# A change to a kernel

A Trainium2 kernel in raw Bass. Each change is traced through the code before it is run; then its result is given, and at the end why.

## The inputs

From the reference program:

~~~python
D_MODEL = 2048
BATCH = 1
SEQ = 256
DEPTH = 1
MIX_WIDTH = D_MODEL
DIFF_WIDTH = MIX_WIDTH // 2
MLA_WIDTH = MIX_WIDTH - DIFF_WIDTH
DH_DIFF = 64
DV_DIFF = 2 * DH_DIFF
H_DIFF = DIFF_WIDTH // DV_DIFF
QK_NOPE = 128
QK_ROPE = 64
QK_HEAD = QK_NOPE + QK_ROPE
V_MLA = 128
H_MLA = MLA_WIDTH // V_MLA
Q_LORA = 512
KV_LORA = 256
ROPE_THETA = 10000.0
D_FF = ((8 * D_MODEL + 3 * 256 - 1) // (3 * 256)) * 256
REL_BUCKETS = 32
REL_MAX_DIST = 128
Q_BLOCK = 128
EPS = 1e-6
Q_DIFF_COLS = H_DIFF * 2 * DH_DIFF
K_DIFF_COLS = H_DIFF * 2 * DH_DIFF
V_DIFF_COLS = H_DIFF * DV_DIFF
IN_COLS = Q_DIFF_COLS + K_DIFF_COLS + V_DIFF_COLS + Q_LORA + KV_LORA + QK_ROPE
CONV_WIDTH = D_MODEL // 2
CONV_K = 3
HEAD_DIM = 128
ATTN_WIDTH = D_MODEL // 2
N_HEADS = ATTN_WIDTH // HEAD_DIM
D_FF_2 = 4 * D_MODEL
BLOCK_Q = 128
SPLIT_SIZES = (CONV_WIDTH, CONV_WIDTH, CONV_WIDTH,
               ATTN_WIDTH, ATTN_WIDTH, ATTN_WIDTH,
               N_HEADS, D_MODEL, D_MODEL)
def setup_inputs(seed=0):
    out = dict(first_inputs(seed))
    for name, value in second_inputs(seed + 1).items():
        if name != "x":
            out[name + "_2"] = value
    return out
def setup_inputs(seed=0):
    import zlib
    import numpy as np
    out = dict(_drawn_inputs(seed))
    spreads = {}
    factors = {'g_norm1': 8.0,
     'g_q_diff': 8.0,
     'g_k_diff': 8.0,
     'lambda_vecs': 8.0,
     'g_subln': 8.0,
     'g_q_a': 8.0,
     'g_kv_a': 8.0,
     'g_q_mla': 8.0,
     'g_k_mla': 8.0,
     'g_norm2': 6.931,
     'g_mix_2': 3.077,
     'b_gate_2': 8.0,
     'g_mlp_2': 15.387,
     'g_final_2': 7.314,
     'b_f_2': 4.275}
    for name, (base, spread) in spreads.items():
        noise = np.random.default_rng([zlib.crc32(name.encode()), seed]).standard_normal(out[name].shape)
        drawn = base * np.exp(spread * noise) if base else spread * noise
        out[name] = __import__('jax').numpy.asarray(drawn.astype(out[name].dtype))
    for name, factor in factors.items():
        out[name] = (out[name] * factor).astype(out[name].dtype)
    return out
~~~

## The kernel

This version passes the check below. Parts that the changes do not touch are left out, as marked.

~~~python
import concourse.bass as bass
from concourse import mybir
from contextlib import ExitStack, contextmanager
import math
import numpy as np
F32 = mybir.dt.float32
F32R = mybir.dt.float32r
ACT = mybir.ActivationFunctionType
ALU = mybir.AluOpType
AX = mybir.AxisListType
P = 128
S = 256
TT = S // P
D = 2048
DC = D // P
NW = 512
UC = 2
DU = 2
RAW = 4
SPL = 4
AHEAD = 3
H = 8
# ... lines 23 to 25 left out
Q_LORA, KV_LORA, ROPE, NOPE = 512, 256, 64, 128
QKH = NOPE + ROPE
LAM0 = 0.8 - 0.6 * math.exp(0.0)
# ... lines 29 to 36 left out
ROWS1 = {}
ROWS2 = {}
for _rows, _names in ((ROWS1, (("c", 16), ("g1", 16), ("g2", 16), ("gqa", 4), ("gkva", 2), ("sh1", 16), ("sc1", 16),
# ... lines 40 to 42 left out
    for _n, _k in _names:
        _rows[_n] = (_at, _k)
# ... lines 45 to 54 stand in the diff
LOADS_A = [k for k, c in enumerate(ORDER) if c == "a"]
assert len(LOADS_A) == 4 * NADA
PARTS = ("sh1", "sc1", "gt1", "sh2", "sc2", "gt2")
# ... lines 58 to 63 stand in the diff
        return [LOADS_A.index(k) for j in after if v % DU == 0 and 0 <= j < len(LOADS_W) - 1
# ... lines 65 to 72 stand in the diff
        self.i = None
# ... lines 74 to 85 left out
        before = dict(self.n)
# ... lines 87 to 93 left out
def build(nc, A, out, scr_bias, scr_x):
    ctx = ExitStack()
    with ctx:
        def sb(name, shape, dt=F32, c=ctx):
            return c.enter_context(nc.sbuf_tensor(name, shape, dt))
        def sem(name):
            return ctx.enter_context(nc.semaphore(name))
        sb("to_line", [P, 96])
# ... lines 102 to 107 stand in the diff
            actT_hi = sb("actT_hi", [P, DC, S], F32R, c1)
            actT_lo = sb("actT_lo", [P, DC, S], F32R, c1)
# ... lines 110 to 116 left out
        x_res = sb("x_res", [P, TT, D])
# ... lines 118 to 120 left out
        stg, sq = work[:, 0, :], work[:, 1, :]
# ... lines 122 to 130 left out
        cols1 = sb("cols1", [P, P])
        cols2 = sb("cols2", [P, P])
        mcol = sb("mcol", [P, len(PARTS), DC])
        part = sb("part", [P, NW])
# ... lines 135 to 137 left out
        gsub = sb("gsub", [P, P])
# ... lines 139 to 145 left out
        sspe = sb("sspe", [P, TT])
        kpe = sb("kpe", [P, TT, ROPE])
# ... lines 148 to 165 left out
        mirror = att[:, 0:P]
# ... lines 167 to 178 left out
        biasW = wide[:, :, :].rearrange("p t n -> p (t n)")[:, 0:H * 384]
        biasE = biasW.rearrange("p (h m) -> p h m", h=H)
        grow = v_tok[:, :, :].rearrange("p t n -> p (t n)")
        acc = [ctx.enter_context(nc.psum_tensor(f"acc{i}", [P, TT, NW], F32)) for i in range(3)]
        bank = [ctx.enter_context(nc.psum_tensor(f"bank{i}", [P, NW], F32)) for i in range(2)]
# ... lines 184 to 188 left out
        acc_free = [sem(f"acc_free{i}") for i in range(3)]
        bank_full = [sem(f"bank_full{i}") for i in range(2)]
        bank_free = [sem(f"bank_free{i}") for i in range(2)]
# ... lines 192 to 209 left out
        dch = sem("dch")
# ... lines 211 to 214 left out
        gain_in = sem("gain_in")
        x_in = sem("x_in")
        part_ready = sem("part_ready")
        mod_ready = sem("mod_ready")
        brow_ready = sem("brow_ready")
# ... lines 220 to 222 left out
        c_ready = sem("c_ready")
# ... lines 224 to 230 stand in the diff
        xg_ready = sem("xg_ready")
# ... lines 232 to 245 left out
        facc_done = sem("facc_done")
# ... lines 247 to 257 stand in the diff
                todo.append(("lat0N",))
# ... lines 259 to 266 left out
            todo += {17: [("qb", 0)], 18: [("qbN", 0)], 19: [("qb", 1)], 20: [("qbT", 0), ("qbN", 1)],
                     21: [("qb", 2)], 22: [("qbT", 1), ("qbN", 2)], 23: [("qb", 3)],
                     24: [("qbT", 2), ("qbN", 3)]}.get(w, [])
            todo += {25: [("qbT", 3), ("kvb", 0), ("kvbN", 0), ("kvb", 1)], 26: [("kvbT", 0), ("kvbN", 1)],
# ... lines 271 to 278 stand in the diff
            order = (("haE", 1), ("ha", 0)) if exp_lag else (("ha", 0), ("haE", 0))
            for s, lag in (("hT", 3), ("ho", 4), ("haW", 1 + exp_lag)) + order:
                if u >= lag and (u - lag) % 2 == 0 and (u - lag) // 2 < H:
                    todo.append((s, (u - lag) // 2))
            return todo
# ... lines 284 to 287 left out
        def _(sp):
            n = [0]
            def load(view, i=None, per=0, width=NW, kind="w"):
# ... lines 291 to 306 left out
            def ada(i=None, per=0):
                a = LOADS_A.index(n[0])
                r, col = a % 4 * 4 * P, ADA[a // 4] * NW
                load(A["w_ada"][r:r + 4 * P, bass.ds(col if i is None else i * NW + col, NW)]
                     .rearrange("(k p) n -> p k n", p=P), i, per, kind="a")
            def group(w, row, rows_, col, width=NW, i=None, per=0):
                for r in range(row, row + rows_, 4 * P):
                    load(w[r:r + 4 * P, bass.ds(col, width)].rearrange("(k p) n -> p k n", p=P), i, per, width)
            def loop(count, per, body):
                start = n[0]
                with sp.Fori(0, count) as i:
                    body(i)
                assert n[0] - start == per and per % RAW == 0
                n[0] += (count - 1) * per
            def pairs(w, row, rows_):
                per = rows_ // (4 * P) * 2
                def body(i):
                    for g in range(2):
                        group(w, row, rows_, i * (2 * NW) + g * NW, i=i, per=per)
                loop(D // (2 * NW), per, body)
            sp.dma_start(cst[:, :], A["consts"][:, 0:C_END]).then_inc(cst_in, 16)
# ... lines 328 to 337 stand in the diff
            for g in range(4):
                group(A["w_q_b"], 0, Q_LORA, g * 2 * QKH, width=2 * QKH)
# ... lines 340 to 395 left out
        def _(pe):
# ... lines 397 to 404 left out
            def taken(fill):
                pe.wait_ge(bank_free[fill[0]], fill[1])
# ... lines 407 to 432 left out
            def part_columns(n_):
                pe.wait_ge(part_ready, L.value("groups", 4 * (n_ + 1), 4))
                b, _ = wait_bank()
                for j in range(4):
                    ins = pe.matmul(bank[b][:, j:j + 1], part[:, j * P:(j + 1) * P], ones[:, 0:1], start=True, stop=True)
                ins.then_inc(bank_full[b], 1)
            def part_row(n_):
                pe.wait_ge(mod_ready, L.value("groups", n_ + 1))
                b, _ = wait_bank()
# ... lines 442 to 446 left out
                ins.then_inc(bank_full[b], 1)
            stages = {}
            def run(todo):
                for s in todo:
                    if s[0] in stages:
# ... lines 452 to 459 stand in the diff
                for j in range(n):
                    ins = pe.transpose(bank[b][:, j * P:(j + 1) * P], src_of(j), ident)
                ins.then_inc(bank_full[b], 1)
                return b, m
            def normT():
                pe.wait_ge(diag_ready, L.next("diag"))
                for k in range(0, DC, 2):
                    b, _ = wait_bank()
# ... lines 468 to 472 left out
                    ins.then_inc(bank_full[b], 1)
# ... lines 474 to 480 left out
            def normed_ready():
                base = L.n.get("tmp", 0)
                L.n["tmp"] = base + DC // 2
                return lambda j: pe.wait_ge(tmp_used, base + j + 1)
            def loop(count, per, body):
                with pe.Fori(0, count) as i:
                    with L.turns(i, count, per):
                        body(i)
            pe.wait_ge(cst_in, 16)
            def cols_of(a, n):
                pe.wait_ge((rows_in, rows2_in)[a], 16 * len((ROWS1, ROWS2)[a]))
                b, _ = wait_bank()
                pe.transpose(bank[b][:, 0:n], rows[0:n, a, :], ident[0:n, 0:n]).then_inc(bank_full[b], 1)
            cols_of(0, NROW1)
            pe.wait_ge(hot_in, 48)
            b, _ = wait_bank()
# ... lines 497 to 530 stand in the diff
                    turn(lambda j: stg[:, (j % 2) * NW + (k + j // 2) * P:(j % 2) * NW + (k + j // 2 + 1) * P], 4)
                    L.next("tmp")
            def qkvT(kind, g):
                pe.wait_ge(stg_ready, L.next("stg"))
                w_ = QKH if kind == "q" else P
                fills[kind, g, 0] = turn(lambda j: stg[:, (2 * (j % 2) + j // 2) * w_:(2 * (j % 2) + j // 2) * w_ + P], 4)
                fills[kind, g, 1] = turn(lambda j: pst[:, j, :], 2)
# ... lines 538 to 540 left out
            def lgt_wait():
                m = L.n.get(("acc", 2), 0)
                L.next(("acc", 2))
# ... lines 544 to 554 stand in the diff
# ... lines 555 to 557 left out
            def dc(h):
# ... lines 559 to 564 left out
                ins.then_inc(bank_full[b], 1)
# ... lines 566 to 580 left out
            def ho(h, v):
                taken(fills["p", h])
                b, m = wait_bank()
                for k in range(TT):
                    ins = pe.matmul(bank[b][:, 0:S], v[:, k, h * P:(h + 1) * P], attT[:, k, :], start=(k == 0),
# ... lines 586 to 600 stand in the diff
                p, pair = w % 2, KV_PAIR[w - 24]
                m = L.n[("acc", pair)]
                L.next(("acc", pair))
                pe.wait_ge(acc_free[pair], m)
# ... lines 605 to 607 left out
                for c in range(2):
                    for t in range(TT):
                        for s, (x, wt) in enumerate(((0, w_hi), (0, w_lo), (1, w_hi))):
                            ins = pe.matmul(acc[pair][:, t, :], MIXT[x][:, 12 + c, t * P:(t + 1) * P],
                                            wt[:, (u0 + c) % SPL, p * NW:(p + 1) * NW], start=c == 0 and s == 0,
# ... lines 613 to 619 stand in the diff
                    taken(fills["out", h + j])
# ... lines 621 to 627 stand in the diff
                    at = {0: lambda: run(heads_at(16)), 1: lambda: [run(heads_at(17)), part_row(16)],
                          2: lambda: run(heads_at(18))}
                group(g % 2, MIXT, 8, k0=8, at=at, ready=(lambda j: outputs_taken(H + UC * j)) if g == 0 else None)
            normT()
            ready = normed_ready()
# ... lines 633 to 775 left out
        def _(act):
            L = Ledger()
            def link(ins):
                ins.then_inc(ach, 1)
                act.wait_ge(ach, L.next("ach"))
            def split():
# ... lines 782 to 787 left out
                if u >= SPL:
                    act.wait_ge(unit_used, L.value("split", u - SPL + 1))
                act.activation(w_hi[:, u % SPL, :], raw[:, ld % RAW, (u % DU) * 1024:(u % DU + 1) * 1024], ACT.Copy) \
                    .then_inc(hi_ready, 1)
            stages = {}
            def run(todo):
                for s in todo:
                    if s[0] in stages:
                        stages[s[0]](*s[1:])
            def unit(todo=()):
# ... lines 798 to 804 stand in the diff
                    if at and j in at:
                        at[j]()
            def sum_ready(ago=0):
                act.wait_ge(unit_used, L.value("unit", L.n["unit"] - ago))
            def next_bank():
# ... lines 810 to 812 left out
                act.wait_ge(bank_full[b], m // 2 + 1 if L.i is None else m // 2 + 1 + L.i * (L.per["bank"] // 2))
                return b
            def skip_banks(n):
                L.n["bank"] = L.n.get("bank", 0) + n
            def bank_to(dst, n=NW, shape=None):
                b = next_bank()
                src = bank[b][:, 0:n]
                if shape:
                    src = src.rearrange("p (k s) -> p k s", k=shape)
                act.activation(dst, src, ACT.Copy).then_inc(bank_free[b], 1)
# ... lines 823 to 857 left out
            def x_sums():
                before_sums()
                junk = work[:, :, :].rearrange("p a n -> p (a n)")
                link(act.activation(junk, x_res[:, 0, :], ACT.Square, accum_out=ss[:, 0:1]))
                act.activation(junk, x_res[:, 1, :], ACT.Square, accum_out=ss[:, 1:2]).then_inc(ss_ready, 1)
            def square(dst, src):
                act.activation(dst, src, ACT.Square).then_inc(sq_ready, 1)
            def loop(count, per, body):
                with act.Fori(0, count) as i:
                    with L.turns(i, count, per):
                        body(i)
            b_ada = lambda name: A["b_ada"][0, PARTS.index(name) * D:(PARTS.index(name) + 1) * D]
            for name, src in (("gqa", A["g_q_a"][0, :]), ("gkva", A["g_kv_a"][0, :]), ("sh1", b_ada("sh1")),
# ... lines 871 to 893 stand in the diff
                    bank_to(dst[:, 4 * (g % 2):4 * (g % 2) + 4, t * P:(t + 1) * P], shape=4)
            def v_out(g, p):
                sum_ready()
                act.activation(v_tok[:, :, (g % 2) * NW:(g % 2 + 1) * NW], acc[p][:, :, :], ACT.Copy) \
                    .then_inc(acc_free[p], 1)
            def v2_out(g, p):
                sum_ready()
                for t in range(TT):
# ... lines 902 to 937 stand in the diff
                a = acc[KV_PAIR[g]][:, :, :].rearrange("p t (h n) -> p t h n", h=2)
# ... lines 939 to 943 left out
            def qkvT(nope, rope_, g):
                bank_to(nope[:, 2 * g:2 * g + 2, :].rearrange("p h s -> p (h s)"))
                bank_to(rope_[:, g, :], S)
            def daE(h):
                act.wait_ge(nmx_ready, L.next("nmx"))
                for j in range(4):
                    ins = act.activation(probs[:, j, :], probs[:, j, :], ACT.Exp, bias=nmx[:, j:j + 1],
                                         accum_out=rs[:, j:j + 1])
# ... lines 952 to 954 left out
            def dc(h):
# ... lines 956 to 961 left out
            def haE(h):
                act.wait_ge(nmx_ready, L.next("nmx"))
                for t in range(TT):
# ... lines 965 to 980 stand in the diff
                          2: lambda: run(heads_at(18))}
# ... lines 982 to 985 left out
            act.wait_ge(mod_ready, 16)
            for k in range(DC // 2):
                scaled(k, mcol[:, 4, :], mcol[:, 3, :])
            def silu_gate(first=False):
# ... lines 990 to 992 left out
                act.activation(sq, acc[0][:, :, :].rearrange("p t n -> p (t n)"), ACT.Silu).then_inc(act_ready, 1)
# ... lines 994 to 1025 left out
            def see_banks(n):
                for _ in range(n):
                    next_bank()
# ... lines 1029 to 1117 left out
        def _(pool):
            made = {"r": 0, "c": 0}
            def link(ins):
                made["c"] += 1
                ins.then_inc(pch, 1)
                pool.wait_ge(pch, made["c"])
# ... lines 1124 to 1134 left out
            pool.dma_start(mirror, A["consts"][:, C_END:C_END + P]).then_inc(hot_in, 16)
# ... lines 1136 to 1140 left out
            for name, src in (("sc2", b_ada("sc2")), ("gt1", b_ada("gt1")), ("gt2", b_ada("gt2")),
# ... lines 1142 to 1144 left out
                pool.dma_start(rows[at_:at_ + k, 1, :], src.rearrange("(k p) -> k p", p=P)).then_inc(rows2_in, 16)
# ... lines 1146 to 1163 stand in the diff
            pool.wait_ge(o_ready, H)
            pool.dma_start(x_res[:, :, :], A["x"][0, :, :].rearrange("(t p) n -> p t n", p=P)).then_inc(xb_in, 16)
# ... lines 1166 to 1168 left out
            pool.dma_start(scr_x, x_res[:, :, :].rearrange("p t n -> p (t n)")).then_inc(x_saved, 16)
# ... lines 1170 to 1172 left out
            pool.dma_start(x_res[:, :, :].rearrange("p t n -> p (t n)"), scr_x).then_inc(xb_in, 16)
# ... lines 1174 to 1177 left out
        def _(dve):
            L = Ledger()
            def link(ins):
                ins.then_inc(dch, 1)
                dve.wait_ge(dch, L.next("dch"))
            def split():
# ... lines 1184 to 1187 left out
                dve.wait_ge(hi_ready, L.next("split"))
                dve.tensor_tensor(w_lo[:, u % SPL, :], raw[:, ld % RAW, (u % DU) * 1024:(u % DU + 1) * 1024],
                                  w_hi[:, u % SPL, :].bitcast(F32), ALU.subtract).then_inc(lo_ready, 1)
            stages = {}
            def run(todo):
                for s in todo:
                    if s[0] in stages:
                        stages[s[0]](*s[1:])
            def unit(todo=()):
                split()
# ... lines 1198 to 1204 stand in the diff
                for c in range(4):
                    k = 4 * (a % 4) + c
                    src = raw[:, ld % RAW, c * NW:(c + 1) * NW]
# ... lines 1208 to 1215 left out
                dve.wait_ge(part_ready, L.value("groups", a + 1, 4))
            def part_sums(a):
# ... lines 1218 to 1243 left out
            def units(n, at=None):
                for j in range(n):
                    unit()
                    if at and j in at:
                        at[j]()
# ... lines 1249 to 1258 left out
            def see_banks(n):
                for _ in range(n):
                    next_bank()
# ... lines 1262 to 1265 left out
            def split_tmp(hi, lo):
# ... lines 1267 to 1272 left out
                dve.tensor_tensor(lo, src, hi.bitcast(F32), ALU.subtract).then_inc(tmp_used, 1)
# ... lines 1274 to 1276 left out
            def inv_rms():
                r = L.next("rstd")
                dve.wait_ge(rstd_ready, r)
                return rstd[:, r % 2, :]
            def inv_rms_used():
                dve.sem_inc(rstd_used, 1)
            ACTT, MIXT = (actT_hi, actT_lo), (mixT_hi, mixT_lo)
            def x_inv_rms():
                dve.wait_ge(xg_summed, L.n["xg"])
                dve.tensor_reduce(ss[:, 0:TT], ssx[:, :, :], AX.X, ALU.add).then_inc(ss_ready, 1)
                return inv_rms()
# ... lines 1288 to 1300 stand in the diff
                for k in (4 * g, 4 * g + 2):
# ... lines 1302 to 1322 left out
            def loop(count, per, body):
                with dve.Fori(0, count) as i:
                    with L.turns(i, count, per):
                        body(i)
            b = next_bank()
            link(dve.tensor_copy(cols1[:, 0:NROW1], bank[b][:, 0:NROW1]))
            dve.sem_inc(bank_free[b], 1)
            dve.sem_inc(col_ready, 1)
            b = next_bank()
# ... lines 1332 to 1345 stand in the diff
            dve.wait_ge(lam_in, 16)
# ... lines 1347 to 1371 stand in the diff
                                       r[:, 0:16].unsqueeze(2).broadcast_to([P, 16, 64]), ALU.mult))
                free(p)
                inv_rms_used()
                g_ = (gq, gk)[g // 2][:, :].unsqueeze(1).broadcast_to([P, 16, 64])
# ... lines 1376 to 1389 stand in the diff
                    ins = dve.tensor_scalar(stg[:, t * NW:t * NW + width], acc[p][:, t, 0:width], r[:, t:t + 1], None,
# ... lines 1391 to 1394 left out
                inv_rms_used()
# ... lines 1396 to 1402 stand in the diff
                          lambda v: v.rearrange("p (t d) -> p t d", t=TT)))
            def latT(nch):
                for k in range(0, nch, 2):
                    split_tmp_to(MIXT, (8 if nch == 4 else 12) + k)
            def qb(g):
                dve.wait_ge(sq_ready, L.next("sq"))
# ... lines 1409 to 1415 stand in the diff
                    ins = dve.tensor_tensor(s4[:, 2 * t:2 * t + 2, :],
                                            acc[p][:, t, 0:2 * QKH].rearrange("p (h d) -> p h d", d=QKH),
# ... lines 1418 to 1427 left out
            def kvb(g):
                dve.wait_ge(sq_ready, L.next("sq"))
                link(dve.tensor_reduce(ss[:, 0:4], sq[:, 0:4 * P].rearrange("p (a d) -> p a d", d=P), AX.X, ALU.add))
                dve.tensor_tensor(ss[:, 0:4].rearrange("p (t h) -> p t h", t=TT),
                                  ss[:, 0:4].rearrange("p (t h) -> p t h", t=TT),
                                  sspe[:, :].unsqueeze(2).broadcast_to([P, TT, 2]), ALU.add).then_inc(ss_ready, 1)
            def kvbN(g):
# ... lines 1435 to 1446 left out
                dve.wait_ge(stg_ready, L.next("stg"))
# ... lines 1448 to 1454 stand in the diff
                for t in range(TT):
# ... lines 1456 to 1495 left out
            def haW(h):
                dve.wait_ge(p_ready, L.next("p"))
                free(2)
# ... lines 1499 to 1514 stand in the diff
                    link(dve.tensor_copy(wide[:, :, n_ * NW:(n_ + 1) * NW], acc[p][:, :, :]))
# ... lines 1516 to 1804 left out
~~~

## The check

Each version is built for the chip and then run in the instruction-level simulator with its race detector on. The run must end, and the outputs must be finite and agree with the reference within bounds. A version can fail by a data race, a semaphore race, a deadlock, NaN or inf, wrong values, a read of memory that it has not written, or a refusal by the build. The simulator fills memory that was never written with NaN and refuses most reads of bytes that still belong to an earlier tile. The race detector takes semaphore waits and drains, with what follows from them, as order. Queue order serves between TensorE's matmuls and transposes, except in the row-tile case below; on another engine it does not order a compute instruction's write after an earlier compute instruction's read, whatever the distance. It also counts as data races, when nothing orders them, two engines on one PSUM bank and 32-partition quadrant, reads included; two matmuls from different row tiles of one tiling mode into one bank and quadrant; and two Pool instructions in which different Q7 cores both read or both write the same 16 partitions, the cores being counted from each operand's start partition. A wait on an engine's compute instruction covers its earlier compute instructions. Most reads of SBUF or PSUM bytes last written under another tensor's name are refused, padding included.

## Change 1, to the kernel above

~~~diff
--- before.py
+++ after.py
@@ -45,10 +45,11 @@
         _at += _k
 NROW1 = sum(k for _, k in ROWS1.values())
 NROW2 = sum(k for _, k in ROWS2.values())
-KV_PAIR = (0, 1, 2, 1)
+KV_PAIR = (1, 0, 2, 0)
 C_ID, C_TRI, C_COS, C_SIN, C_MASK, C_END = 0, 128, 256, 320, 384, 512
-ORDER = "a" * 32
-ORDER += "wa" * 48 + "w" * 6
+GAPS = [2, 2, 2] + [3, 3, 2] * 2 + [2] * 6 + [1] * 36 + [0] * 3
+ORDER = "a" * 10 + "".join("w" + "a" * g for g in GAPS)
+assert len(GAPS) == 54 and sum(GAPS) == 80 - 10
 ORDER += "w" * 8 + ("w" + "wa" * 4 + "w" * 7) * 4 + "w" * 12 * 6 + "w" * 4
 ORDER += "w" * (24 + 24 + 16 + 32 + 16 + 16 * 8)
 LOADS_W = [k for k, c in enumerate(ORDER) if c == "w"]
@@ -58,6 +59,8 @@
 ADA = [4 * j + g for g in range(4) for j in (0, 1)] + [4 * j + g for g in range(4) for j in (3, 4)]
 ADA += [4 * j + g for j in (2, 5) for g in range(4)]
 GT2 = 5 * D // NW
+def on_pe(a):
+    return a < 32 or (a < 80 and a % 2 == 0)
 def modulation(u):
     def products(v):
         after = [0, 1] if v == 0 else [v // DU + 1]
@@ -65,8 +68,14 @@
                 for k in range(LOADS_W[j] + 1, LOADS_W[j + 1])]
     events = [("row", a // 4) for a in products(u - 2) if a % 4 == 3 and ADA[a // 4] >= GT2] if u >= 2 else []
     if u >= 1:
-        events += [("columns", a // 4) for a in products(u - 1) if a % 4 == 3]
-    return events + [("part", a) for a in products(u)]
+        events += [("columns", a // 4) for a in products(u - 1)[-1:] if a % 4 == 3]
+    for a in products(u):
+        if a % 4 == 0 and a - 1 in products(u):
+            events.append(("columns", a // 4 - 1))
+        events.append(("part", a))
+    return events
+def banks_of(u):
+    return len([1 for what, n_ in modulation(u) if what != "part" or on_pe(n_)])
 class Ledger:
     def __init__(self):
         self.n = {}
@@ -102,6 +111,8 @@
         raw = sb("raw", [P, RAW, DU * UC * NW])
         w_hi = sb("w_hi", [P, SPL, UC * NW], F32R)
         w_lo = sb("w_lo", [P, SPL, UC * NW], F32R)
+        with ExitStack() as c1:
+            xT = sb("xT", [P, DC, S], F32, c1)
         mixT_hi = sb("mixT_hi", [P, DC, S], F32R)
         mixT_lo = sb("mixT_lo", [P, DC, S], F32R)
         with ExitStack() as c1:
@@ -224,7 +235,6 @@
         col_ready = sem("col_ready")
         lam_in = sem("lam_in")
         lam_exp = sem("lam_exp")
-        pe_row = sem("pe_row")
         xb_in = sem("xb_in")
         gt_in = sem("gt_in")
         gt_used = sem("gt_used")
@@ -247,11 +257,16 @@
         const_set = sem("const_set")
         lam_sum = sem("lam_sum")
         conv_ready = sem("conv_ready")
+        h_scaled = sem("h_scaled")
+        h_ready = sem("h_ready")
         r_kept = sem("r_kept")
         y_ready = sem("y_ready")
         y_out = sem("y_out")
-        def window(w):
-            todo = []
+        def window(v):
+            todo = {-5: [("qk", 0)], -4: [("qkN", 0)], -3: [("qk", 2), ("qkT", 0)], -2: [("qkN", 2)],
+                    -1: [("qkT", 2), ("v", 4)], 7: [("qk", 1)], 8: [("qkN", 1)], 10: [("qkT", 1)], 15: [("qk", 3)],
+                    16: [("qkN", 3)], 18: [("qkT", 3)], 23: [("v", 5)]}.get(v, [])
+            w = v - 24
             if w == 7:
                 todo.append(("lat0",))
             if w == 8:
@@ -271,8 +286,8 @@
                      27: [("kvbT", 1), ("kvb", 2)], 28: [("kvbN", 2), ("kvb", 3)],
                      29: [("kvbT", 2), ("kvbN", 3)], 30: [("kvbT", 3)]}.get(w, [])
             for s, lag in (("dd", 8), ("dcN", 6), ("dc", 5), ("db", 4), ("daW", 2), ("da", 1), ("daE", 1)):
-                if w >= lag and (w - lag) % 3 == 0 and (w - lag) // 3 < H:
-                    todo.append((s, (w - lag) // 3))
+                if v >= lag and (v - lag) % 6 == 0 and (v - lag) // 6 < H:
+                    todo.append((s, (v - lag) // 6))
             return todo
         def heads_at(u, exp_lag=0):
             todo = []
@@ -328,10 +343,12 @@
             for name, src in (("c", A["c"][0, :]), ("g1", A["g_norm1"][0, :]), ("g2", A["g_norm2"][0, :])):
                 at_, k = ROWS1[name]
                 sp.dma_start(rows[at_:at_ + k, 0, :], src.rearrange("(k p) -> k p", p=P)).then_inc(rows_in, 16)
-            for _ in range(8):
+            for _ in range(10):
                 ada()
-            loop(3, 8, lambda i: [ada(i, 8) for _ in range(8)])
-            for g in range(6):
+            for q in range(4):
+                for g in (0, 2, 4):
+                    group(A["w_in"], q * 4 * P, 4 * P, g * NW)
+            for g in (1, 3, 5):
                 group(A["w_in"], 0, D, g * NW)
             group(A["w_in"], 0, D, LAT)
             group(A["w_in"], 0, D, LAT + NW, width=KV_LORA + ROPE)
@@ -452,8 +469,8 @@
                         stages[s[0]](*s[1:])
             def modulate():
                 for what, n_ in modulation(L.n["unit"] - 1):
-                    if what != "part":
-                        {"columns": part_columns, "row": part_row}[what](n_)
+                    if what != "part" or on_pe(n_):
+                        {"part": part_sums, "columns": part_columns, "row": part_row}[what](n_)
             ACTT, MIXT = (actT_hi, actT_lo), (mixT_hi, mixT_lo)
             def turn(src_of, n):
                 b, m = wait_bank()
@@ -497,34 +514,27 @@
             pe.matmul(bank[b][0:H, :], relb[:, :], hot, start=True, stop=True).then_inc(bank_full[b], 1)
             pe.wait_ge(c_ready, 1)
             pe.wait_ge(const_set, 3)
-            def shift_scale(half_):
-                def body(i):
-                    for n_ in (4 * half_, 4 * half_ + 1):
-                        for r in range(4):
-                            part_sums(4 * n_ + r)
-                        part_columns(n_)
-                loop(2, {"groups": 2, "load": 8, "bank": 10}, body)
-            shift_scale(0)
+            def four_parts(n_):
+                for r in range(4):
+                    part_sums(4 * n_ + r)
+                part_columns(n_)
+            four_parts(0)
+            pe.wait_ge(x_in, 16)
+            normT()
+            four_parts(1)
             cols_of(1, NROW2)
             pe.wait_ge(bias_in, 16)
-            for n_ in range(3):
-                pe.wait_ge(brow_ready, n_ + 1)
-                for j in range(2):
-                    ins = pe.matmul(acc[2][:, j, :], mirror, biasW[:, (2 * n_ + j) * NW:(2 * n_ + j + 1) * NW],
-                                    start=True, stop=True)
-                ins.then_inc(pe_row, 1)
-            shift_scale(1)
-            pe.wait_ge(x_in, 16)
-            normT()
-            ready = normed_ready()
+            for n_ in range(6):
+                b, _ = wait_bank()
+                pe.matmul(bank[b][:, :], mirror, biasW[:, n_ * NW:(n_ + 1) * NW], start=True, stop=True) \
+                    .then_inc(bank_full[b], 1)
+            part_sums(8)
+            part_sums(9)
             fills = {}
             def qkT(g):
                 pe.wait_ge(stg_ready, L.next("stg"))
                 for t in range(TT):
                     fills["qk", g, t] = turn(lambda j: stg[:, t * NW + j * P:t * NW + (j + 1) * P], 4)
-            for g in range(6):
-                group(g % 2, ACTT, DC, at={2: (lambda g=g: qkT(g - 1))} if 1 <= g <= 4 else None,
-                      ready=ready if g == 0 else None)
             def latT(nch):
                 pe.wait_ge(stg_ready, L.next("stg"))
                 for k in range(0, nch, 2):
@@ -544,11 +554,12 @@
                 if m:
                     pe.wait_ge(acc_free[2], m)
             def da(h):
-                if h == 0:
-                    for f in [f for k, f in fills.items() if k[0] == "qk"]:
-                        taken(f)
-                    for p in range(2):
-                        pe.wait_ge(acc_free[p], 3)
+                if h in (0, 4):
+                    for g in (h // 4, h // 4 + 2):
+                        for t in range(TT):
+                            taken(fills["qk", g, t])
+                if h == 4:
+                    pe.wait_ge(acc_free[0], 3)
                 lgt_wait()
                 for c in range(2):
                     for t in range(TT):
@@ -586,15 +597,23 @@
                                     stop=(k == 1))
                 ins.then_inc(bank_full[b], 1)
                 fills["out", H + h] = (b, m)
-            stages.update({"lat0T": lambda: latT(4), "lat1T": lambda: latT(2), "qbT": lambda g: qkvT("q", g),
+            stages.update({"qkT": qkT, "lat0T": lambda: latT(4), "lat1T": lambda: latT(2), "qbT": lambda g: qkvT("q", g),
                            "kvbT": lambda g: qkvT("k", g), "da": da, "db": attwT, "dc": dc, "dd": dd,
                            "ha": ha, "hT": attwT, "ho": lambda h: ho(h, v_mla)})
+            for u in range(24):
+                q, p, j = u // 6, u % 6 // 2, u % 2
+                if u % 6 == 0:
+                    pe.wait_ge(h_ready, q + 1)
+                unit(p, ACTT, 4 * q + UC * j, q == 0 and j == 0, q == 3 and j == 1, todo=window(u - 24))
+            for v in range(24):
+                unit((v // 8) % 2, ACTT, UC * (v % 8), v % 8 == 0, v % 8 == 7, todo=window(v))
             for w in range(16):
-                unit(w // 8, ACTT, UC * (w % 8), w % 8 == 0, w % 8 == 7, NW if w < 8 else KV_LORA + ROPE, window(w))
+                unit(1 - w // 8, ACTT, UC * (w % 8), w % 8 == 0, w % 8 == 7, NW if w < 8 else KV_LORA + ROPE,
+                     window(24 + w))
             for w in range(16, 24):
                 if w == 16:
                     pe.wait_ge(tmp_used, L.n["tmp"])
-                unit((w // 2) % 2, MIXT, 8 + UC * (w % 2), w % 2 == 0, w % 2 == 1, 2 * QKH, window(w))
+                unit(1 - (w // 2) % 2, MIXT, 8 + UC * (w % 2), w % 2 == 0, w % 2 == 1, 2 * QKH, window(24 + w))
             for w in range(24, 28):
                 if w == 24:
                     pe.wait_ge(tmp_used, L.n["tmp"])
@@ -613,7 +632,7 @@
                                             stop=c == 1 and s == 2)
                     if p == 1:
                         ins.then_inc(unit_used, 1)
-                run(window(w))
+                run(window(24 + w))
                 modulate()
             def outputs_taken(h):
                 for j in range(UC):
@@ -621,7 +640,7 @@
             for u in range(16):
                 if u < 4:
                     outputs_taken(UC * u)
-                unit((u // 4) % 2, MIXT, UC * (u % 4), u % 4 == 0, u % 4 == 3, todo=window(28 + u) + heads_at(u))
+                unit((u // 4) % 2, MIXT, UC * (u % 4), u % 4 == 0, u % 4 == 3, todo=window(52 + u) + heads_at(u))
             for g in range(4):
                 at = {1: lambda g=g: part_row(16 + g)}
                 if g == 0:
@@ -798,7 +817,7 @@
                 split()
                 L.next("unit")
                 run(todo)
-                skip_banks(len([e for e in modulation(L.n["unit"] - 1) if e[0] != "part"]))
+                skip_banks(banks_of(L.n["unit"] - 1))
             def units(n, at=None):
                 for j in range(n):
                     unit()
@@ -871,23 +890,34 @@
                               ("sc1", b_ada("sc1")), ("sh2", b_ada("sh2"))):
                 at_, k = ROWS1[name]
                 act.dma_start(rows[at_:at_ + k, 0, :], src.rearrange("(k p) -> k p", p=P)).then_inc(rows_in, 16)
+            act.dma_start(x_res[:, :, :], A["x"][0, :, :].rearrange("(t p) n -> p t n", p=P)).then_inc(x_in, 16)
             act.wait_ge(col_ready, 1)
             act.wait_ge(const_set, 3)
             act.activation(ccol[:, :, 0:1], cols1[:, 0:DC].unsqueeze(2), ACT.Silu).then_inc(c_ready, 1)
+            act.wait_ge(x_in, 16)
+            x_sums()
+            skip_banks(2 + 5)
+            for k in range(0, DC, 2):
+                bank_to(xT[:, k:k + 2, :].rearrange("p k s -> p (k s)"))
+            skip_banks(5 + 1)
+            def modulated(q):
+                act.wait_ge(mod_ready, 2 * (q + 1))
+                for k in range(4 * q, 4 * q + 4):
+                    ins = act.activation(xT[:, k, :], xT[:, k, :], ACT.Identity, scale=mcol[:, 1, k:k + 1],
+                                         bias=mcol[:, 0, k:k + 1])
+                ins.then_inc(h_scaled, 1)
+            modulated(0)
+            for n_ in range(6):
+                bank_to(biasW[:, n_ * NW:(n_ + 1) * NW])
+            skip_banks(2)
             act.wait_ge(lam_sum, 1)
             act.activation(lsc[:, 2:4], lsc[:, 0:2], ACT.Exp).then_inc(lam_exp, 1)
-            skip_banks(3 + 8 * 5)
-            act.wait_ge(x_in, 16)
-            x_sums()
             for _ in range(AHEAD):
                 split()
-            act.wait_ge(mod_ready, 8)
-            for k in range(DC // 2):
-                scaled(k, mcol[:, 1, :], mcol[:, 0, :])
-            def qk_sums(p):
+            def qk_sums(g):
                 sum_ready()
                 before_sums()
-                square(sq, acc[p][:, :, :].rearrange("p t n -> p (t n)"))
+                square(sq, acc[g // 2][:, :, :].rearrange("p t n -> p (t n)"))
             def qk_out(g):
                 dst = (qT, kT)[g // 2]
                 for t in range(TT):
@@ -902,36 +932,27 @@
                     ins = act.activation(v_tok[:, t, (g % 2) * NW:(g % 2 + 1) * NW], acc[p][:, t, :], ACT.Copy,
                                          scale=r_mix[:, t:t + 1])
                 ins.then_inc(acc_free[p], 1)
-            for g in range(6):
-                at = {}
-                if g < 4:
-                    at[7] = lambda g=g: qk_sums(g % 2)
-                else:
-                    at[7] = lambda g=g: v_out(g, g % 2)
-                if 1 <= g <= 4:
-                    at[2] = lambda g=g: qk_out(g - 1)
-                units(8, at)
             def lat0():
                 sum_ready()
                 before_sums()
                 for t in range(TT):
-                    ins = act.activation(sq[:, t * NW:(t + 1) * NW], acc[0][:, t, :], ACT.Square,
+                    ins = act.activation(sq[:, t * NW:(t + 1) * NW], acc[1][:, t, :], ACT.Square,
                                          accum_out=ss[:, t:t + 1])
                 ins.then_inc(ss_ready, 1)
             def lat1():
                 sum_ready()
                 before_sums()
-                act.activation(kpe[:, :, :], acc[1][:, :, KV_LORA:KV_LORA + ROPE], ACT.Copy)
+                act.activation(kpe[:, :, :], acc[0][:, :, KV_LORA:KV_LORA + ROPE], ACT.Copy)
                 for t in range(TT):
                     act.activation(sq[:, t * NW + KV_LORA:t * NW + KV_LORA + ROPE],
-                                   acc[1][:, t, KV_LORA:KV_LORA + ROPE], ACT.Square, accum_out=sspe[:, t:t + 1])
-                    ins = act.activation(sq[:, t * NW:t * NW + KV_LORA], acc[1][:, t, 0:KV_LORA], ACT.Square,
+                                   acc[0][:, t, KV_LORA:KV_LORA + ROPE], ACT.Square, accum_out=sspe[:, t:t + 1])
+                    ins = act.activation(sq[:, t * NW:t * NW + KV_LORA], acc[0][:, t, 0:KV_LORA], ACT.Square,
                                          accum_out=ss[:, t:t + 1])
                 ins.then_inc(ss_ready, 1)
             def qb(g):
                 sum_ready()
                 before_sums()
-                square(sq[:, 0:4 * QKH].rearrange("p (t n) -> p t n", t=TT), acc[g % 2][:, :, 0:2 * QKH])
+                square(sq[:, 0:4 * QKH].rearrange("p (t n) -> p t n", t=TT), acc[1 - g % 2][:, :, 0:2 * QKH])
             def kvb(g):
                 sum_ready(1 if g == 3 else 0)
                 before_sums()
@@ -965,16 +986,21 @@
                     ins = act.activation(probs[:, t, :], lgt[:, t, :], ACT.Exp, bias=nmx[:, t:t + 1], scale=SC_M,
                                          accum_out=rs[:, t:t + 1])
                 ins.then_inc(p_ready, 1)
-            stages.update({"lat0": lat0, "lat0T": lambda: [scaled(k, cols1[:, ROWS1["gqa"][0]:]) for k in range(2)],
+            stages.update({"qk": qk_sums, "qkT": qk_out, "v": lambda g: v_out(g, {4: 2, 5: 0}[g]),
+                      "lat0": lat0, "lat0T": lambda: [scaled(k, cols1[:, ROWS1["gqa"][0]:]) for k in range(2)],
                       "lat1": lat1, "lat1T": lambda: scaled(0, cols1[:, ROWS1["gkva"][0]:]),
                       "qb": qb, "qbT": lambda g: qkvT(q_nope, q_rope, g), "kvb": kvb,
                       "kvbT": lambda g: qkvT(k_nope, k_rope, g), "daE": daE, "db": pT, "dc": dc,
                       "dd": lambda h: bank_hi_to(mixT_hi[:, h, :], S), "haE": haE, "hT": pT,
                       "ho": lambda h: bank_hi_to(mixT_hi[:, H + h, :], S)})
-            for w in range(28):
-                unit(window(w))
+            for u in range(24):
+                if u in (4, 10, 16):
+                    modulated((u + 2) // 6)
+                unit(window(u - 24))
+            for v in range(52):
+                unit(window(v))
             for u in range(16):
-                unit(window(28 + u) + heads_at(u))
+                unit(window(52 + u) + heads_at(u))
             for g in range(4):
                 if g == 0:
                     at = {0: lambda: run(heads_at(16)), 1: lambda: [run(heads_at(17)), skip_banks(1)],
@@ -1146,18 +1172,15 @@
             for dst, src in ((gq, A["g_q_diff"]), (gk, A["g_k_diff"]), (gsub, A["g_subln"]), (gqm, A["g_q_mla"]),
                              (gkm, A["g_k_mla"]), (bf, A["b_f_2"])):
                 pool.dma_start(dst[:, :], src[0, :].partition_broadcast(P)).then_inc(gain_in, 16)
-            pool.dma_start(x_res[:, :, :], A["x"][0, :, :].rearrange("(t p) n -> p t n", p=P)).then_inc(x_in, 16)
             pool.wait_ge(const_set, 3)
             pool.wait_ge(brow_ready, 1)
             pool.dma_start(scr_bias, brow).then_inc(brow_out, 16)
             pool.wait_ge(brow_out, 16)
             pool.dma_start(biasE, bass.AP(scr_bias.tensor, 0, [[1, P], [512, H], [1, 384]])).then_inc(bias_in, 16)
             inv_rms(D, TT)
-            for _ in range(4):
-                inv_rms(64, 16)
-            sizes = {"lat0": (Q_LORA, 2), "lat1": (KV_LORA, 2), "qb": (QKH, 4), "kvb": (QKH, 4), "dc": (P, 2)}
-            for w in range(28 + 16):
-                for s in window(w):
+            sizes = {"qk": (64, 16), "lat0": (Q_LORA, 2), "lat1": (KV_LORA, 2), "qb": (QKH, 4), "kvb": (QKH, 4), "dc": (P, 2)}
+            for v in range(-24, 52 + 16):
+                for s in window(v):
                     if s[0] in sizes:
                         inv_rms(*sizes[s[0]])
             pool.wait_ge(lgt_full, H)
@@ -1198,7 +1221,7 @@
                 L.next("unit")
                 run(todo)
                 for what, n_ in modulation(L.n["unit"] - 1):
-                    {"part": part_products, "columns": part_columns, "row": part_row}[what](n_)
+                    {"part": part_sums if on_pe(n_) else part_products, "columns": part_columns, "row": part_row}[what](n_)
             def part_products(a):
                 ld = LOADS_A[a]
                 dve.wait_ge(raw_in[ld % RAW], L.landed(ld))
@@ -1288,13 +1311,14 @@
             def group_ready():
                 L.next("xg")
                 dve.sem_inc(xg_ready, 1)
-            def norm(first=False):
-                r = inv_rms() if first else x_inv_rms()
+            def diagonal(r):
                 for t in range(TT):
                     ins = dve.tensor_scalar(diag[:, t, :], ident, r[:, t:t + 1], None, ALU.mult)
                 link(ins)
                 inv_rms_used()
                 dve.sem_inc(diag_ready, 1)
+            def norm():
+                diagonal(x_inv_rms())
                 for k in range(0, DC, 2):
                     split_tmp_to(ACTT, k)
             def x_split(T, g):
@@ -1332,14 +1356,14 @@
             dve.tensor_copy(brow, bank[b][0:H, :]).then_inc(brow_ready, 1)
             dve.wait_ge(brow_ready, 1)
             dve.sem_inc(bank_free[b], 1)
-            def shift_scale(half_):
-                def body(i):
-                    for n_ in (4 * half_, 4 * half_ + 1):
-                        for r in range(4):
-                            part_sums(4 * n_ + r)
-                        part_columns(n_)
-                loop(2, {"groups": 2, "bank": 10, "dch": 3}, body)
-            shift_scale(0)
+            def four_parts(n_):
+                for r in range(4):
+                    part_sums(4 * n_ + r)
+                part_columns(n_)
+            four_parts(0)
+            diagonal(inv_rms())
+            see_banks(8)
+            four_parts(1)
             b = next_bank()
             link(dve.tensor_copy(cols2[:, 0:NROW2], bank[b][:, 0:NROW2]))
             dve.sem_inc(bank_free[b], 1)
@@ -1347,25 +1371,31 @@
             lv = lvec.rearrange("p (a b d) -> p a b d", a=2, b=2)
             link(dve.tensor_tensor(lprod, lv[:, :, 0, :], lv[:, :, 1, :], ALU.mult))
             dve.tensor_reduce(lsc[:, 0:2], lprod, AX.X, ALU.add).then_inc(lam_sum, 1)
-            for n_ in range(3):
-                dve.wait_ge(pe_row, n_ + 1)
-                dve.tensor_copy(biasW[:, n_ * 2 * NW:(n_ + 1) * 2 * NW], acc[2][:, :, :].rearrange("p a n -> p (a n)")) \
-                    .then_inc(brow_ready, 1)
+            dve.wait_ge(gain_in, 16 * 6)
+            link(dve.tensor_scalar(gsub[:, :], gsub[:, :], 1.0 - LAM0, None, ALU.mult))
+            def modulated(q):
+                dve.wait_ge(h_scaled, q + 1)
+                src = xT[:, 4 * q:4 * q + 4, :]
+                hi = actT_hi[:, 4 * q:4 * q + 4, :]
+                link(dve.tensor_copy(hi, src))
+                dve.tensor_tensor(actT_lo[:, 4 * q:4 * q + 4, :], src, hi.bitcast(F32), ALU.subtract) \
+                    .then_inc(h_ready, 1)
+            modulated(0)
+            L.n["bank"] += 6
+            bias_fills = [(m % 2, m // 2 + 1) for m in (L.n["bank"] - 2, L.n["bank"] - 1)]
+            part_sums(8)
+            part_sums(9)
+            for _ in range(AHEAD):
+                split()
             dve.wait_ge(lam_exp, 1)
             link(dve.tensor_tensor(lam[:, :], lsc[:, 2:3], lsc[:, 3:4], ALU.subtract))
             link(dve.tensor_scalar(lam[:, :], lam[:, :], LAM0, None, ALU.add))
-            dve.wait_ge(gain_in, 16 * 6)
-            link(dve.tensor_scalar(gsub[:, :], gsub[:, :], 1.0 - LAM0, None, ALU.mult))
-            shift_scale(1)
-            for _ in range(AHEAD):
-                split()
-            norm(first=True)
             def qk(g):
                 dve.wait_ge(sq_ready, L.next("sq"))
                 dve.tensor_reduce(ss[:, 0:16], sq.rearrange("p (a d) -> p a d", d=64), AX.X, ALU.add) \
                     .then_inc(ss_ready, 1)
             def qkN(g):
-                p = g % 2
+                p = g // 2
                 r = inv_rms()
                 link(dve.tensor_tensor(stg.rearrange("p (a d) -> p a d", d=64),
                                        acc[p][:, :, :].rearrange("p t (a d) -> p (t a) d", d=64),
@@ -1376,14 +1406,6 @@
                 dve.tensor_tensor(stg.rearrange("p (a d) -> p a d", d=64), stg.rearrange("p (a d) -> p a d", d=64), g_,
                                   ALU.mult).then_inc(stg_ready, 1)
                 L.next("stg")
-            for g in range(6):
-                at = {}
-                if g < 4:
-                    at[7] = lambda g=g: qk(g)
-                if 1 <= g <= 4:
-                    at[0] = lambda g=g: qkN(g - 1)
-                    at[2] = lambda: see_banks(2)
-                units(8, at)
             def lat(p, width):
                 r = inv_rms()
                 for t in range(TT):
@@ -1396,7 +1418,7 @@
             def two(x):
                 return x.unsqueeze(2).broadcast_to([P, TT, 2, ROPE // 2])
             def lat1():
-                lat(1, KV_LORA)
+                lat(0, KV_LORA)
                 link(dve.tensor_tensor(kpe[:, :, :], kpe[:, :, :],
                                        gkm[:, NOPE:QKH].unsqueeze(1).broadcast_to([P, TT, ROPE]), ALU.mult))
                 link(rope(kpe[:, :, :], cos, sin, kr[:, :, :], TT,
@@ -1409,7 +1431,7 @@
                 dve.tensor_reduce(ss[:, 0:4], sq[:, 0:4 * QKH].rearrange("p (a d) -> p a d", d=QKH), AX.X, ALU.add) \
                     .then_inc(ss_ready, 1)
             def qbN(g):
-                p = g % 2
+                p = 1 - g % 2
                 r = inv_rms()
                 s4 = stg[:, 0:4 * QKH].rearrange("p (a d) -> p a d", d=QKH)
                 for t in range(TT):
@@ -1448,7 +1470,8 @@
                 inv_rms_used()
             def da(h):
                 if h == 0:
-                    dve.wait_ge(brow_ready, 4)
+                    for b, m in bias_fills:
+                        dve.wait_ge(bank_free[b], m)
                 dve.wait_ge(lgt_full, L.next("lgt"))
                 lg = lgt.rearrange("p (c t) s -> p c t s", c=2)
                 pr = probs[:, :, :].rearrange("p (c t) s -> p c t s", c=2)
@@ -1499,16 +1522,20 @@
                 weights_of_head()
             def ho(h):
                 bank_lo_to(mixT_lo[:, H + h, :], mixT_hi[:, H + h, :], S)
-            stages.update({"lat0N": lambda: lat(0, Q_LORA), "lat0T": lambda: latT(4), "lat1N": lat1,
+            stages.update({"qk": qk, "qkN": qkN, "qkT": lambda g: see_banks(2), "lat0N": lambda: lat(1, Q_LORA), "lat0T": lambda: latT(4), "lat1N": lat1,
                       "lat1T": lambda: latT(2), "qb": qb, "qbN": qbN, "qbT": lambda g: see_banks(2), "kvb": kvb,
                       "kvbN": kvbN, "kvbT": lambda g: see_banks(2), "da": da, "daW": daW,
                       "db": lambda h: see_banks(1), "dc": dc, "dcN": dcN,
                       "dd": lambda h: bank_lo_to(mixT_lo[:, h, :], mixT_hi[:, h, :], S),
                       "ha": ha, "haW": haW, "hT": lambda h: see_banks(1), "ho": ho})
-            for w in range(28):
-                unit(window(w))
+            for u in range(24):
+                if u in (4, 10, 16):
+                    modulated((u + 2) // 6)
+                unit(window(u - 24))
+            for v in range(52):
+                unit(window(v))
             for u in range(16):
-                unit(window(28 + u) + heads_at(u))
+                unit(window(52 + u) + heads_at(u))
                 if u % 4 == 3:
                     p, n_ = (u // 4) % 2, u // 4
                     sum_ready()
~~~

### Trace

1. The hunks in order.
- Constants: `KV_PAIR` goes from `(0, 1, 2, 1)` to `(1, 0, 2, 0)`. `ORDER` is built from `GAPS`. `on_pe`, `banks_of` and new `modulation` ordering are added.
- SBUF: `xT` [P,16,256] F32 in its own stack, closed before `mixT_hi`.
- Semaphores: `pe_row` removed, `h_scaled` and `h_ready` added. `window` is re-based to v, with w = v - 24.
- SP: 10 ada loads, then q/k/v first halves by row quarter, then groups 1, 3, 5.
- PE: unrolled `four_parts`, early `normT`, bias through `bank`, new unit loops. The pairs of LAT and q_b are swapped to `1 - ...`.
- ACT: x DMA, `xT` fills, `modulated`, bias fills, swapped accs, unit loops over 24, 52 and 16.
- Pool: x DMA gone, rms sizes taken from `window`.
- DVE: `diagonal`, `modulated`, `bias_fills`, swapped accs, same unit loops.
- Unchanged: the mixer loop `unit((u // 4) % 2, MIXT, ...)` on PE and `p, n_ = (u // 4) % 2, u // 4` on DVE.

2. Load totals. `GAPS` has 3+6+6+36+3 = 54 entries and sums to 6+16+12+36 = 70. With 10 leading and 16 later "a" this gives 96, which is 4 × 24 for `ADA`. The "w" count stays 54. Closed.

3. Does `xT` clash with `mixT_hi`? Both take 16*256*4 = 16384 bytes, and the closed stack lets them share an address. ACT writes `xT` before DVE and ACT read it. The last read is DVE's `modulated(3)` before u=16. The first `mixT_hi` write is ("dd", 0) at v=8, behind `h_ready`, PE's units and `unit_used`. Ordered, and no bytes are read under the wrong name.

4. Do bank counts agree in the prologue? PE: 0 cols, 1 hot, 2-6 `four_parts(0)`, 7-14 `normT`, 15-19 `four_parts(1)`, 20 cols2, 21-26 bias, 27-28 parts 8 and 9. ACT: skip 7, take 8, skip 6, take 6, skip 2 = 29. DVE: 2+5+8+5+1+6+2 = 29. `bias_fills` comes from fills 25 and 26: (1,13) and (0,14). Bank 1 has fills 1,3,...,25 = 13, and bank 0 has 0,2,...,26 = 14. The waits in `da` name the right ACT releases. Closed.

5. Is each bias slice overwritten while it is read? PE reads `biasW` slice n, and ACT writes slice n only after that fill's `bank_full`. The slices are disjoint and end at 3072 = H*384. Closed.

6. Can the modulation run late? `modulated(1)` wants `mod_ready` 4 before u=4. products(0) is a10-a13, with columns 2 emitted before part 12. products(2) is a14, a15, with columns 3 at u=3. `modulated(2)` at u=10 wants 6: products(4) = 16-18, (6) = 19-21 with columns 4 inside, (8) = 22, 23, columns 5 at u=9. `ADA` alternates sh1 and sc1 per column quarter, so 2(q+1) groups cover quarter q. Closed.

7. Raw slots at the start: loads 10 w0, 11 a10, 12 a11, 13 w1, 14 a12, 15 a13, 16 w2. Three `AHEAD` splits need w0 and w1; slot 1 is freed by part 9. Iteration 0 needs loads 14 and 15, whose slots come from w0 (both units split) and a10. Closed.

8. Accumulators in the first half. u=18,19 finish pair 0, and ("qk", 0) is at -5, i.e. u=19. u=20,21 finish pair 1, and ("qk", 2) is at -3. u=22,23 finish pair 2, and `v_out(4, 2)` is at -1. v=0 reuses pair 0 after `qkN(0)` at -4, v=8 pair 1 after `qkN(2)` at -2, and v=16 pair 0 after `qkN(1)` at 8. `da(4)` at v=25 waits `acc_free[0]` 3: qkN(0), qkN(1), v_out(5). LAT takes pair 1 at v=24 after `qkN(3)` at 16, and pair 0 at v=32 after `v_out(5, 0)`. All have a release in an earlier window.

9. Accumulators in the second half, by w. q_b: w=16 pair 1, 18 pair 0, 20 pair 1, 22 pair 0. kv_b: w=24 pair 1, 25 pair 0, 26 pair 2, 27 pair 0. For w=27 the release of pair 0 is `kvbN(1)` in window 26. DVE's iteration 26 can run, because the two increments at PE w=25 (`if p == 1: ins.then_inc(unit_used, 1)`, c=0,1) cover units 24 and 25.

10. The next user of pair 0 is the mixer's u=0, w=28: `unit((u // 4) % 2, ...)` with u=0 gives pair 0. Which instruction frees pair 0 from the kv_b fill of w=27? `window` gives kvb 3 at w=28 and `("kvbN", 3)` at w=29. Before the change fill 3 was on pair 1, and the mixer did not want pair 1 until u=4, w=32. Now the fill sits on the pair wanted at once.

11. Can DVE reach window 29 before PE finishes unit 28? Number units so that n is the one of iteration w. On ACT, `unit` calls `split()` before `run(todo)`. Three splits were made ahead, so iteration n splits unit n+3, and `act.wait_ge(unit_used, L.value("split", u - SPL + 1))` gives n+3-4+1 = n. Units 0 to n-1 must be used. For w=29 this means unit 28, the mixer's first, is complete. DVE's iteration 29 also calls `split()` first, with `dve.wait_ge(hi_ready, L.next("split"))`, and that hi is the one ACT withholds. So `kvbN(3)` cannot start until unit 28 has raised `unit_used`.

12. Does PE's unit 28 truly wait? The body of PE's `unit` is left out, but the kv_b loop prints the protocol: `m = L.n[("acc", pair)]`, `L.next`, `pe.wait_ge(acc_free[pair], m)`. The same counters and `acc_free` serve all fills; `da` waits `acc_free[0]` 3 for precisely three unit fills. The body of `kvbN` is also left out. ACT's `kvb` printed lines show no release of the accumulator. The normalised result needs `inv_rms`, which is available only to `kvbN`, so the release belongs there. The visible reuse of a pair two steps after its fill (fill 1 at w=25, kvbN(1) at 26, refill at 27) fits that.

13. The cycle: PE unit 28 waits `acc_free[0]` from DVE `kvbN(3)`. DVE iteration 29 waits `hi_ready` from ACT. ACT iteration 29 waits `unit_used` from PE unit 28. `sum_ready(1 if g == 3 else 0)` lets `kvb(3)` itself run in window 28, but not `kvbN(3)` in 29. No timing changes this.

14. Remaining places: Pool's `inv_rms` order follows `window`, so -5 and -3, then 7 and 15, as DVE's stages do. `da(0)` waits `acc_free[2]` 1 from `v_out`. `kvb(2)` takes pair 2 at v=50, after the last `da` at v=43 and its `daE`/`daW` by 45. No earlier fault appears.

15. Weighing: the prologue, aliasing and bank counts close. The one fault is the mirrored `KV_PAIR` against the unmirrored mixer loop, a circular wait on every schedule. The forecast is that the run stops at the mixer's first unit, before any output is written.

Verdict before the run: it deadlocks (chance of passing: 8 in 100).

### Result

The version deadlocked.

~~~text
DeadlockException: Deadlock detected!
simulate(): machine quiescent with 12 timeline(s) still parked — deadlock:
  Core 0: DVE waits for PE, PE waits for ACT, ACT waits for DVE.
  The program has branches, so an instruction said to be still to come may never run.
  Core 0: DVE is stuck at I-11843 (TensorReduce, kernel.py:1517): lgt_full (Sem123) is 8 and must be >= 9. PE I-2804 (Matmult, kernel.py:589) would add 1, but comes 18 instructions after I-2783, where PE is stuck; 15 more instructions would add to it.
  Core 0: PE is stuck at I-2783 (EventSemaphore, just before kernel.py:435): acc_free0 (Sem107) is 7 and must be >= 8. ACT I-9876 (Activation, kernel.py:932) would add 1, but comes 604 instructions after I-8835, where ACT is stuck; 34 more instructions would add to it.
  Core 0: ACT is stuck at I-8835 (Activation, kernel.py:986): nmx_ready (Sem125) is 8 and must be >= 9. DVE I-11845 (TensorScalarPtr, kernel.py:1518) would add 1, but comes 1 instruction after I-11843, where DVE is stuck; 15 more instructio
~~~

## Trying a fix

Steps 10 to 13 found this fault: PE's `acc_free0` 7, needing 8, is the mixer's unit 28 missing the release of kv_b fill 3. DVE (`lgt_full` 8 of 9) and ACT (`nmx_ready` 8 of 9) stop earlier, in window 28's `ha(0)` and `haE(0)`, before `kvbN(3)`.

~~~diff
--- before.py
+++ after.py
@@ -46,5 +46,5 @@
 NROW1 = sum(k for _, k in ROWS1.values())
 NROW2 = sum(k for _, k in ROWS2.values())
-KV_PAIR = (1, 0, 2, 0)
+KV_PAIR = (1, 0, 2, 1)
 C_ID, C_TRI, C_COS, C_SIN, C_MASK, C_END = 0, 128, 256, 320, 384, 512
 GAPS = [2, 2, 2] + [3, 3, 2] * 2 + [2] * 6 + [1] * 36 + [0] * 3
~~~

Fill 3 at w=27 takes pair 1, released by `kvbN(0)` in window 25. The mixer's first unit then needs seven releases of pair 0, the last from `kvbN(1)` in window 26, and pair 1 is wanted again only at w=32, after `kvbN(3)` at 29. The mixer and later groups keep their pairs. The risks are a left-out line that fixes a pair by hand and a second fault behind the deadlock, such as a race; both weigh moderately. Chance of passing: 80 in 100.

The patched version passed the check.

The run passed, so the deadlock is gone and no second fault showed behind it; the patched version was not run on a chip. The patch cures the fault. It gives up only the last entry of the mirrored `KV_PAIR`, and no wait is added. That `kvbN` releases pairs 0 and 1 rests on left-out lines, which the forecast states without "likely".

## Why change 1 failed

The rule is the code's own: a wait needs an increment that can run before it. Here the increment stood in a stage behind work that itself waits for PE's blocked unit. Before the change, pair 0's last fill ahead of the mixer was kv_b 0, whose `kvbN(0)` runs at w=25, and kv_b 3 sat on pair 1, which the mixer wants only at w=32. A chip would hang too, since the engines synchronise only through semaphores (the Trainium skill, the architecture overview).

The trace in hindsight. The decisive step was 10, which set the kv_b 3 fill beside the mixer's first unit; step 11 showed that `kvbN(3)` cannot run before that unit is done. Step 13 is false for where the engines stop: "DVE iteration 29 waits `hi_ready` from ACT. ACT iteration 29 waits `unit_used`". Both are parked in iteration 28, in `ha(0)` and `haE(0)`. The cycle that stopped the run needs only two engines: DVE's `ha(0)` waits for `lgt_full` from PE's `ha(0)`, which stands behind PE's unit 28, and unit 28 waits for `kvbN(3)`, which stands behind DVE's `ha(0)`. The message names ACT's line 932 for the missing `acc_free0` increment; that line is in `v2_out`, which releases a later fill, while by the count of fills the eighth release is that of kv_b 3. The `split()` bound of step 11 is right, but would only be met afterwards. Step 12 rested on the left-out bodies of `unit` and `kvbN`; the count of releases and the pass of the patched version agree with it. That version ran to the end, so steps 4 to 9 hid no fault that the check finds.

To carry over. When accumulator pairs are swapped in a software pipeline, recheck each pair's first fill in the next, unchanged loop: the pair's last release before it must stand in a stage that the other engines can reach without that fill or any PE work queued behind it.
